# A change to a kernel

A Trainium2 kernel in raw Bass. Each change is traced through the code before it is run; then its result is given, and at the end why.

## The inputs

From the reference program:

~~~python
D_MODEL = 1024
BATCH = 1
SEQ = 128
DEPTH = 2
DEC_BATCH = 1
DEC_SEQ = 256
PAST_LEN = 128
GRID_W = 64
N_HEADS = 8
N_KV_HEADS = 4
HEAD_DIM = 64
KV_GROUP = N_HEADS // N_KV_HEADS
ROPE_THETA = 10000.0
Q_BLOCK = 128
ATTN_Q_W = N_HEADS * HEAD_DIM
ATTN_KV_W = N_KV_HEADS * HEAD_DIM
GMLP_GROUPS = 4
GMLP_CHUNK = 128
GMLP_GROUP_W = 128
GMLP_W = GMLP_GROUPS * GMLP_GROUP_W
DN_HEADS = 4
DN_DK = 128
DN_DV = 128
DN_W = DN_HEADS * DN_DV
DN_CHUNK = 64
CONV_K = 5
N_DIR = 2
N_BRANCH = 3
BRANCH_W = 512
IN_SIZES = (ATTN_Q_W, ATTN_KV_W, ATTN_KV_W, GMLP_W, GMLP_W, 3 * DN_W, N_DIR * DN_HEADS, N_DIR * DN_HEADS, DN_W, N_BRANCH * D_MODEL)
IN_W = sum(IN_SIZES)
FFN_DIM = 2816
N_EXPERTS = 8
TOP_K = 2
EXPERT_DIM = 1408
N_MOD = 6
EPS = 1e-6
kernel_name = 'hybrid_diffusion_prefix_trunk_step'
~~~

The reference program's inputs, by name, type and shape:

~~~text
x_prompt: float32 [1, 128, 1024]
x_sample: float32 [1, 256, 1024]
cache_attn_k: float32 [1, 2, 128, 4, 64]
cache_attn_v: float32 [1, 2, 128, 4, 64]
state_delta: float32 [1, 2, 2, 4, 128, 128]
c: float32 [1, 1024]
c_ctx: float32 [1024]
ada_w: float32 [2, 1024, 6144]
ada_b: float32 [2, 6144]
norms: float32 [2, 4, 1024]
w_in: float32 [2, 1024, 7184]
qk_norm: float32 [2, 2, 64]
gmlp_norm: float32 [2, 512]
gmlp_ws: float32 [2, 4, 128, 128]
gmlp_bs: float32 [2, 4, 128]
dn_conv: float32 [2, 5, 1536]
dn_a_log: float32 [2, 2, 4]
dn_dt_bias: float32 [2, 2, 4]
dn_norm: float32 [2, 128]
w_branch: float32 [2, 3, 512, 1024]
w_out: float32 [2, 1024, 1024]
ffn_w_gate: float32 [1, 1024, 2816]
ffn_w_up: float32 [1, 1024, 2816]
ffn_w_down: float32 [1, 2816, 1024]
moe_router: float32 [1, 1024, 8]
moe_w_gate: float32 [1, 8, 1024, 1408]
moe_w_up: float32 [1, 8, 1024, 1408]
moe_w_down: float32 [1, 8, 1408, 1024]
~~~

## The kernel

This version passes the check below. Parts that the changes do not touch are left out, as marked.

~~~python
import math
from contextlib import ExitStack
import numpy as np
import concourse.bass as bass
from concourse import mybir
F32 = mybir.dt.float32
F32R = mybir.dt.float32r
BF16 = mybir.dt.bfloat16
U32 = mybir.dt.uint32
I32 = mybir.dt.int32
ALU = mybir.AluOpType
ACT = mybir.ActivationFunctionType
AX = mybir.AxisListType
P = 128
D = 1024
KT = D // P
DEPTH = 2
CTX, LAT = 128, 256
TOK = CTX + LAT
NT = TOK // P
# ... lines 21 to 23 left out
CHUNK = 64
CONV_K = 5
FFN = 2816
NE, ED = 8, 1408
# ... lines 28 to 41 left out
    at = [expert_at(item, side) for item, side in BY_RANK]
# ... lines 43 to 68 left out
ADA_M, ADA_G = 32, 4
# ... lines 70 to 86 left out
TILE = ((0, 0), (1, 2), (2, 1))
TCOL = (0, LAT0, LAT0 + P)
# ... lines 89 to 125 left out
def build(nc, cst_d, x_prompt, x_sample, cache_k, cache_v, state_in, c, c_ctx, ada_w, ada_b, norms, w_in, qk_norm,
          gmlp_norm, gmlp_ws, gmlp_bs, dn_conv, dn_a_log, dn_dt_bias, dn_norm, w_branch, w_out, ffn_g, ffn_u, ffn_d,
          router, moe_g, moe_u, moe_d, xpark, y_prompt, y_sample, new_k, new_v, new_s):
    ctx = ExitStack()
    with ctx:
        def sb(name, n, dt=F32):
            return ctx.enter_context(nc.sbuf_tensor(name, [P, n], dt))
# ... lines 133 to 135 left out
        def sb_at(name, n):
            t = sb(name, n)
# ... lines 138 to 141 left out
        ring = sb_at("ring", NSLOT * SLOT)
        H = sb_at("hT", KT * TOK)
        GT = sb_at("gates", 24 * TOK)
        CV = sb_at("conv", 12 * COUT)
        KK_ = sb("ktok", NT * 512)
        OT = sb_at("oT", 12 * TOK)
        RX = sb_at("work", 10240)
        cst = sb("cst", NRES)
        lmask = sb("lmask", NMASK, BF16)
        rows = sb("rowsT", 64 + 96 + 24 + 120)
        modv = sb("modv", DEPTH * 96)
        sm = sb("small", SMALL)
        def v3(ap, a):
            return ap.rearrange("p (a b) -> p a b", a=a)
        hT, xt = v3(H[:, :], KT), v3(RX[:, 0:NT * D], NT)
# ... lines 157 to 166 left out
        ident, inclL, inclU, same, ones = (cst[:, i * P:(i + 1) * P] for i in range(5))
# ... lines 168 to 170 left out
        iota8 = cst[:, 773:773 + NE]
# ... lines 172 to 232 left out
        hT_hi = v3(upper("hT_hi", "work", 7168, KT * TOK)[:, :], KT)
        hT_lo = v3(upper("hT_lo", "hT", 0, KT * TOK)[:, :], KT)
        granules = upper("w_gran", "work", 3072, SLOT)[:, :].rearrange("p (g k n) -> p g k n", g=4, k=KT)
        ba_hi, ba_lo = (v3(x, KT) for x in (lambda b: (b[:, 0:P], b[:, P:2 * P]))(upper("ba_split", "oT", 4352, 2 * P)))
        hid_hi = v3(upper("hid_hi", "gates", 0, FG * TOK)[:, :], FG)
        hid_lo = v3(upper("hid_lo", "conv", 0, FG * TOK)[:, :], FG)
        hidf = v3(GT[:, FG * TOK:FG * TOK + 2 * TOK], 2)
        ada_buf = RX[:, 6144:7168]
        o_hi, o_lo = v3(upper("o_hi", "work", 1536, 12 * TOK)[:, :], 12), v3(upper("o_lo", "oT", 0, 12 * TOK)[:, :], 12)
        wb_hi = [v3(upper(n, w, f, 12 * 256)[:, :], 12) for n, w, f in (("wb_hi_a", "work", 7168), ("wb_hi_b", "hT", 0))]
        merged_hi, merged_lo = (v3(upper(n, w, f, KT * TOK)[:, :], KT) for n, w, f in (("merged_hi", "gates", 0), ("merged_lo", "conv", 1536)))
        wo_hi = (v3(upper("wo_hi_a", "hT", 0, 6 * 512)[:, :], 6), v3(upper("wo_hi_b", "gates", 3072, 2 * 512)[:, :], 2),
# ... lines 245 to 257 left out
        def kk(n):
            m_off[1] += n
            assert m_off[1] <= NT * 512
            return KK_[:, m_off[1] - n:m_off[1]]
# ... lines 262 to 266 left out
        side_y = gt(512)
        esel = v3(gt(NT * SLOTS), NT)
        route = gt(NROUTE)
# ... lines 270 to 276 stand in the diff
        own, own2, own3 = (v3(kk(NI * NE), NI) for _ in range(3))
        key, nrank, over, to_rest = (kk(NE) for _ in range(4))
        given = v3(kk(NE * 4), NE)
        looked = kk(NE * 4 * NE).rearrange("p (e a r) -> p e a r", e=NE, a=4)
        past = v3(kk(NT * NE), NT)
        it_e, it_lo = kk(NI), kk(NI)
        picks = tuple(v3(kk(NT * NE), NT) for _ in range(2))
        place2 = v3(kk(NT * 2), NT)
        row_of = kk(NT * 2).bitcast(U32)
        lrow = kk(TOK)
# ... lines 287 to 296 left out
        def set_end(units):
            return ADA_SET[units[-1]] + 1
# ... lines 299 to 304 left out
        beta, gg, t1, t2, beg, edec, eg = (v3(small(24), NT) for _ in range(7))
# ... lines 306 to 314 left out
        m8, i8, i8f = (stats[:, 24 * i:24 * (i + 1)] for i in range(3))
        oh0, oh1, comb = (v3(small(24), NT) for _ in range(3))
        scP = small(KT * (ADA_M + ADA_W - 2)).rearrange("p (k m) -> p k m", k=KT)
        baw = OT[:, 4224:4352]
# ... lines 319 to 325 stand in the diff
            return banks[:, 512 * b:512 * (b + 2)].rearrange("p (b n) -> p b n", b=2)[:, :, 0:w]
        s_slot = [sem(f"slot{i}_full") for i in range(NSLOT)]
        S = {n: sem(n) for n in PER}
        (cst_in, mask_in, rows_in, x_in, bf_ok, rt_mm, rt_ev, side_out, sc_ok, ada_mm, ada_ev, ada_t, ada_cp, mod_ok, lw_in, cache_in, parked,
         unparked, kv_out, st_out, st_in, y_out, gu_g, gu_u, gu_s, gu_f, gu_hi, gu_h, w_hi, w_lo, down_mm, rl_mm, rl_e, ht_mm, ht_ev, route_in,
         ots_full, mw_hi, mv_lo, th_mm, hh_ok, hl_ok, ga_lo, mg_mm, msg_ok, mh_ok, ga_mm, ga_ev, dn_mm, yt_ok,
         route_ok, s_zero, zero_out, rows0, rows1, rows2, xs_in, ys_out, y_a, y_s, xo_ev, sp_turn, act_step, dve_step, pool_step) = (sem(n) for n in (
            "cst_in mask_in rows_in x_in bf_ok rt_mm rt_ev side_out sc_ok ada_mm ada_ev ada_t ada_cp mod_ok lw_in cache_in parked "
            "unparked kv_out st_out st_in y_out gu_g gu_u gu_s gu_f gu_hi gu_h w_hi w_lo down_mm rl_mm rl_e ht_mm ht_ev route_in "
            "ots_full mw_hi mv_lo th_mm hh_ok hl_ok ga_lo mg_mm msg_ok mh_ok ga_mm ga_ev dn_mm yt_ok "
            "route_ok s_zero zero_out rows0 rows1 rows2 xs_in ys_out y_a y_s xo_ev sp_turn act_step dve_step pool_step").split())
# ... lines 337 to 343 left out
        side_mm, side_s, side_g, side_t, side_u, side_yt = gu_g, gu_s, gu_f, gu_u, gu_h, gu_hi
        gate_order, turns = [], []
        for v, (item_v, side_v) in enumerate(VISITS):
            if item_v is not None:
# ... lines 348 to 365 left out
        def side_done(s, j):
            return FG + slots.index((s, j)) + 1
# ... lines 368 to 373 left out
        def sides_before(v):
            return sum(s is not None for _, s in VISITS[:v])
# ... lines 376 to 387 left out
            def link(ins):
                n[0] += 1
                ins.then_inc(step, 1)
                eng.wait_ge(step, n[0])
# ... lines 392 to 396 left out
        for layer, at in enumerate(ADA_AT):
            for ada, first, last in (("", 0, 2), (0, 2, 3), (1, 3, 4), (2, 4, 7), ("d0", 7, 9), ("d1", 9, 14), ("oc", 14, 18), ("wo", 18, 20), ("nb", 0, 0)):
# ... lines 399 to 481 left out
        for v, (item_v, s) in enumerate(VISITS):
# ... lines 483 to 527 left out
        def parts_of(j):
            return range(len(M_PART[j]))
# ... lines 530 to 558 left out
        def m_upper(act, j, h, i):
            if h == 0:
                act.wait_ge(m_sem(j, visit_of(i)), m_full(j, visit_of(i)))
            nc.scalar.activation(m_half(w_upper[j % 2], j, h), m_half(m_place(j, visit_of(i)), j, h), ACT.Copy).then_inc(mw_hi, 1)
        def m_lower(eng, op, j, h, i, done):
            eng.wait_ge(mw_hi, M_IT * i + parts_to(j) + h + 1)
            op.tensor_tensor(m_half(m_place(j, visit_of(i), True), j, h), m_half(m_place(j, visit_of(i)), j, h), m_half(w_upper[j % 2], j, h).bitcast(F32),
                             ALU.subtract).then_inc(done, 1)
        def m_split(pe, j, h, i):
            pe.wait_ge(mv_lo, M_IT * i + parts_to(j) + h + 1)
# ... lines 569 to 580 left out
        def _(sp):
# ... lines 582 to 586 left out
            for u, (kind, *at) in enumerate(order):
# ... lines 588 to 599 left out
                if kind == "w" and at[1] == 9:
                    sp.wait_ge(s_zero, at[0] + 1)
                    sp.dma_start((xslots, yslots)[at[0]].rearrange("(i p) n -> p i n", p=P),
                                 RX[:, 6144:7168].unsqueeze(1).to_broadcast([P, NI, D])).then_inc(zero_out, 16)
# ... lines 604 to 629 left out
            def moe_load(e, j, v):
# ... lines 631 to 634 left out
                if j < M_GU:
                    n0 = 512 * (j // 2)
                    for g, w in enumerate((moe_g, moe_u)):
# ... lines 638 to 659 left out
            def place_free(v, j):
                v0, j0 = held_by[v, j]
                item, s = VISITS[v0]
                if item is None:
                    sp.wait_ge(side_mm, side_done(s, j0))
# ... lines 665 to 678 left out
            sp.wait_ge(route_ok, 5)
# ... lines 680 to 715 left out
        def _(pool):
            link = linker(pool, pool_step)
            def bc(ap, n):
                return ap.unsqueeze(2).to_broadcast([ap.shape[0], ap.shape[1], n])
# ... lines 720 to 729 left out
            for layer in range(DEPTH):
# ... lines 731 to 734 left out
                for dst, src in ((v3(baw, KT), w_in[layer, :, C_BA:C_BA + 16].rearrange("(k p) n -> p k n", p=P)),
                                 (ggain, gmlp_norm[layer].partition_broadcast(P)),
                                 (qkgain, qk_norm[layer].rearrange("a d -> (a d)").partition_broadcast(P)),
                                 (expa, dn_a_log[layer].rearrange("a d -> (a d)").partition_broadcast(P)),
                                 (dtb, dn_dt_bias[layer].rearrange("a d -> (a d)").partition_broadcast(P)),
# ... lines 740 to 746 stand in the diff
                def lower_block(i, m):
                    wait(pool, "w_up", layer, up_n(i, m) + 1)
                    nc.gpsimd.tensor_tensor(wblock(layer, i, m, True), wblock(layer, i, m), upper_block(layer, i, m).bitcast(F32),
                                            ALU.subtract).then_inc(S["p_lo"], 1)
# ... lines 751 to 767 left out
                for pair in range(3):
                    if pair:
                        wait(pool, "s_or", layer, 2 * pair)
                    for d in range(2):
                        t = TILE[pair][d]
                        h4 = slice(4 * d, 4 * d + 4)
                        nc.gpsimd.tensor_tensor(D_VU[d], vtok[:, t], bc(beta[:, t, h4], DK), ALU.mult)
                        link(nc.gpsimd.tensor_tensor(D_KW[d], ktok[:, t], bc(beg[:, t, h4], DK), ALU.mult))
                    for d in range(2):
                        wait(pool, "d_e", layer, 4 * pair + d + 1)
                        nc.gpsimd.tensor_tensor(D_M[d], D_M[d], bc(beta[:, TILE[pair][d], 4 * d:4 * d + 4], CHUNK),
# ... lines 779 to 783 left out
                    for s in range(1, LAST + 1):
                        for d in range(2):
# ... lines 786 to 789 left out
                            nc.gpsimd.tensor_tensor(D_C[d], D_M[d], lm[:, s, d].unsqueeze(1).to_broadcast([P, DNH, CHUNK]),
                                                    ALU.mult).then_inc(S["d_ct"], 1)
                    wait(pool, "d_uu", layer, 5 * pair + LAST)
                    for d in range(2):
                        t = TILE[pair][d]
                        nc.gpsimd.tensor_tensor(D_KD[d], ktok[:, t], bc(edec[:, t, 4 * d:4 * d + 4], DK), ALU.mult).then_inc(S["d_kd"], 1)
# ... lines 796 to 808 left out
            pool.wait_ge(route_ok, 6)
# ... lines 810 to 832 left out
        def _(pe):
            mm = nc.tensor.matmul
            def tr(out, in_):
                return nc.tensor.transpose(out, in_, ident)
# ... lines 837 to 843 left out
            def ada_quad(n, half, b):
# ... lines 845 to 850 left out
                for j in range(ADA_G):
                    k = ADA_G * half + j
                    last = mm(B[b][ADA_M * j:ADA_M * (j + 1), :], scP[:, k, ADA_W - 2 - 2 * c:ADA_W - 2 - 2 * c + ADA_M],
# ... lines 854 to 856 left out
            def ada_turn(units, b, buf):
                w = 2 * len(units)
                pe.wait_ge(ada_ev, set_end(units))
                for m in range(4):
                    last = mm(B[b][:, w * m:w * (m + 1)], buf[:, m * P:(m + 1) * P], ada_sel[:, 0:w], start=True, stop=True)
                last.then_inc(ada_t, 1)
# ... lines 863 to 866 left out
            def turn_x(layer, idx, between=None, ks=range(KT)):
                for k in ks:
                    if k == 4 and between:
                        between()
# ... lines 871 to 877 left out
            def gain_row(layer, a, g, half, b):
                for k in range(4):
                    last = mm(B[b][:, k * P:(k + 1) * P], mod[:, layer, a, 4 * half + k, g:g + 1].to_broadcast([P, P]), ident,
# ... lines 881 to 884 left out
            def feature_step(layer, n, i, m, k):
                out, hi, lo = feature_bank(n)[:, 0:TOK], upper_block(layer, i, m)[:, k], wblock(layer, i, m, True)[:, k]
# ... lines 887 to 927 left out
            for layer in range(DEPTH):
# ... lines 929 to 931 left out
                if layer == 0:
# ... lines 933 to 937 left out
                    pe.wait_ge(ada_cp, set_end(ADA_FIRST))
# ... lines 939 to 956 left out
                def row_sums():
                    pe.wait_ge(ada_cp, set_end(at["p"]))
# ... lines 959 to 979 left out
                for t in range(NT):
                    c0 = 32 * t
# ... lines 982 to 1101 left out
                for pair in range(3):
# ... lines 1103 to 1116 left out
                    for half, j0 in ((0, 4), (1, 0)):
                        for d in range(2):
                            for h in range(DNH):
                                for c in range(2):
                                    c0 = TCOL[TILE[pair][d]] + CHUNK * c
# ... lines 1122 to 1124 left out
                    if dn_ada:
                        ada_turn(dn_ada, 0, dn_rows)
                        pe.wait_ge(ada_cp, set_end(dn_ada))
# ... lines 1128 to 1209 left out
                for m in range(8):
                    if m == 1:
                        pe.wait_ge(ada_cp, set_end(at["oc"]))
# ... lines 1213 to 1218 left out
                    for b in range(3):
                        out = B[2 + 3 * (m % 2) + b][:, 0:TOK]
# ... lines 1221 to 1241 left out
                for t in range(NT):
                    if t == NT - 1:
                        pe.wait_ge(ada_cp, set_end(at["wo"]))
# ... lines 1245 to 1266 left out
                ada_quads(at["nb"], 7)
                turn_x(layer, 1)
                ada_turn(at["nb"], 7, ada_buf)
# ... lines 1270 to 1279 left out
                def gate_up(j, it=None):
                    first = 2 * j + (2 * FF_LOOP * it if it is not None else 0)
                    parts = [(v3(hi, KT), v3(lo, KT)) for _, hi, lo in ff_parts(j)]
                    for n in range(4):
# ... lines 1284 to 1290 left out
                        split_product(B[2 * g + r][:, 0:TOK], lambda k: hi[:, k, r * P:(r + 1) * P],
                                      lambda k: lo[:, k, r * P:(r + 1) * P], hT_hi, hT_lo, KT,
                                      h_ready if (j, r, g) == (0, 0, 0) and it is None else None).then_inc(done, 1)
                if layer == 0:
                    gate_up(0)
                    pe.wait_ge(mod_ok, 4)
                    pe.wait_ge(ada_cp, set_end(at["nb"]))
# ... lines 1298 to 1305 left out
                    for u in range(FF_DN):
# ... lines 1307 to 1309 left out
                        (_, hi, lo), = ff_parts(j)
# ... lines 1311 to 1322 left out
                                last.then_inc(S["y_mm"], 1)
                        if u < FF_DN - 1:
                            last.then_inc(down_mm, 1)
# ... lines 1326 to 1332 stand in the diff
                        for k in range(4):
                            last = tr(B[H_BANK[n]][:, k * P:(k + 1) * P], hT[:, 4 * half + k, t * P:(t + 1) * P])
                        last.then_inc(ht_mm, 1)
# ... lines 1336 to 1342 stand in the diff
                            pe.wait_ge(ada_cp, set_end(at["nb"]))
# ... lines 1344 to 1354 stand in the diff
                            for t in range(NT):
                                last = mm(B[4 + half][:, (m % 4) * P:(m % 4 + 1) * P], h2tok[:, t, m * P:(m + 1) * P], esel[:, t],
                                          start=t == 0, stop=t == NT - 1)
# ... lines 1358 to 1363 left out
                    pe.wait_ge(route_ok, 4)
                    gather(0)
                    gather(1)
                    def product(outs, j, h, v, x_hi, x_lo, n_k):
                        hi, lo = m_view(w_upper[j % 2], j), m_view(m_place(j, v, True), j)
                        for q in m_tiles(j, h):
                            k = m_first(j) + q
                            for g, out in enumerate(outs):
                                mm(out, x_hi[:, k], hi[:, q, g], start=k == 0, stop=False)
                                mm(out, x_hi[:, k], lo[:, q, g], start=False, stop=False)
                            for g, out in enumerate(outs):
                                last = mm(out, x_lo[:, k], hi[:, q, g], start=False, stop=k == n_k - 1)
                        return last
                    def side_slot(v, j):
# ... lines 1378 to 1394 left out
                        last.then_inc(side_mm, 1)
                    def side_turn(s, b):
                        pe.wait_ge(side_g, gated(s, b))
                        for m in range(2):
                            part = CH[0] if P * m >= side_cols(b, 1) else slice(0, P)
                            n = part.stop
                            last = nc.tensor.transpose(side_bank(s)[:, P * m:P * m + n], side_h[s % 2][part, P * m:P * (m + 1)], ident[part, 0:n])
# ... lines 1402 to 1417 left out
                    def main_slot(j, i):
                        outs = [B[x][:, 0:b_width(j // 2)] for x in GU_BANK[j // 2]] if j < M_GU else [B[x][:, :] for x in OUT_BANK]
                        x_hi, x_lo, n_k, done = (xg_hi, xg_lo, KT, mg_mm) if j < M_GU else (ehid_hi, ehid_lo, FE, dn_mm)
                        for h in parts_of(j):
# ... lines 1422 to 1489 left out
                    for v, (item_v, side_v) in enumerate(VISITS):
                        if item_v is not None and side_v is not None:
                            pair_visit(item_v, v)
                        elif item_v is not None:
                            main_visit(item_v, v)
                    pe.wait_ge(route_ok, 5)
# ... lines 1496 to 1505 left out
        def _(act):
# ... lines 1507 to 1525 left out
            def h_upper(layer, idx, split=True, between=None):
                act.wait_ge(mod_ok, 4 * layer + 2 * idx + 1)
                for k in range(0, KT, 2):
# ... lines 1529 to 1535 left out
                    if split:
                        for i, made in enumerate(("h_a", "h_d")):
                            wait(act, made, layer, 4 * idx + k // 2 + 1)
                            copy(hT_hi[:, k + i], hT[:, k + i]).then_inc(S["h_hi"], 1)
# ... lines 1540 to 1561 left out
            for layer in range(DEPTH):
# ... lines 1563 to 1575 left out
                else:
                    upper_w(layer, 0, 0)
                    h_upper(layer, 0)
                    act.wait_ge(ada_cp, set_end(ADA_AT[0]["n4"]))
                for m in range(1, 4):
                    upper_w(layer, 0, m)
                act.wait_ge(lw_in, 16 * (7 + 6 * layer))
                copy(ba_hi, v3(baw, KT)).then_inc(S["w_up"], 1)
                wait(act, "pads", layer, 1)
                for j in range(12):
                    wait(act, "proj_mm", layer, j + 1)
                    copy(pre[:, j, 2:2 + CTX], feature_bank(j)[:, 0:CTX])
                    copy(pre[:, j, CTX + 6:CTX + 6 + LAT], feature_bank(j)[:, CTX:TOK]).then_inc(S["proj_ev"], 1)
# ... lines 1589 to 1592 left out
                copy(baT, feature_bank(T_BA)[0:16, 0:TOK]).then_inc(S["proj_ev"], 1)
# ... lines 1594 to 1624 left out
                act.wait_ge(lw_in, 16 * (7 + 6 * layer))
# ... lines 1626 to 1666 left out
                for i in range(n_at + 4):
                    if i < n_at:
                        t, j = divmod(i, 4)
                        w = P if t == 0 else TOK
# ... lines 1671 to 1680 left out
                    if 1 <= i <= n_at:
                        j = i - 1
                        w = P if j < 4 else TOK
# ... lines 1684 to 1692 left out
                def gates_of(pair, spot):
                    while ngate[0] < filled(pair, spot):
                        evac(T_G + ngate[0], gates[:, ngate[0]], width=TOK)
# ... lines 1696 to 1779 left out
                ada_copy(at["nb"], 7, ada_buf)
                x_root(layer, 1, 2)
                def silu(idx, r, later):
# ... lines 1783 to 1785 left out
                    go(sgb[:, r], B[r][:, 0:TOK], ACT.Silu).then_inc(gu_s, 1)
                if layer == 0:
# ... lines 1788 to 1805 left out
                    y_root(layer, 1, 2)
                    x_root(1, 0, 1)
                    ada_copy(at["n4"], 7, ada_buf)
# ... lines 1809 to 1817 stand in the diff
                    def gathered(i):
                        for half in range(2):
                            act.wait_ge(ga_mm, 2 * i + half + 1)
# ... lines 1821 to 1829 left out
                    def ahead(j, h, i):
                        j2, i2 = (j + 2, i) if j + 2 < M_GU + M_DN else (j + 2 - M_GU - M_DN, i + 1)
                        m_used(act, j, next((x for x in parts_of(j) if m_end(j2, h) <= m_end(j, x)), m_last(j)), i)
                        m_upper(act, j2, h, i2)
# ... lines 1834 to 1840 left out
                    def side_silu(s, b):
                        act.wait_ge(side_mm, side_done(s, 2 * b + 1))
# ... lines 1843 to 1852 left out
                    def side_outs(s):
                        act.wait_ge(side_mm, side_done(s, M_GU + M_DN - 1))
# ... lines 1855 to 1857 left out
                    def pair_upper(i, v):
                        a, c = VISITS[v][1], VISITS[v + 1][1]
                        def ahead_of(j):
                            j2 = (j + 2) % (M_GU + M_DN)
                            for h in parts_of(j2):
# ... lines 1863 to 1902 left out
                    def item_upper(i, last, v=None):
# ... lines 1904 to 1918 left out
                        for j in range(M_GU, M_GU + 2):
                            for h in parts_of(j + 2):
# ... lines 1921 to 1924 left out
                        if not last:
                            for j in (M_GU + 2, M_GU + 3):
                                for h in parts_of(j + 2 - M_GU - M_DN):
                                    ahead(j, h, i)
                        for half in range(2):
                            out_half(half, i)
                    for j in range(2):
                        for h in parts_of(j):
                            m_upper(act, j, h, 0)
                    gathered(0)
                    for v, (item_v, side_v) in enumerate(VISITS):
                        if item_v is not None and side_v is not None:
                            pair_upper(item_v, v)
                        elif item_v is not None:
                            item_upper(item_v, False, v)
                    act.wait_ge(route_ok, 5)
# ... lines 1941 to 1946 left out
            for q, b in enumerate((0, 1, 5, 7)):
                wait(act, "gr_mm", DEPTH - 1, 4 + q + 1)
                copy(grow[:, q // 2, 512 * (q % 2):512 * (q % 2 + 1)], B[b][:, :]).then_inc(S["gr_ev"], 1)
            def scaled(t):
                act.wait_ge(moved[t], 64)
                go(yrow[0][:, t], yrow[0][:, t], ACT.Copy, scale=m8[:, 8 * t:8 * t + 1]).then_inc(y_a, 1)
# ... lines 1953 to 1963 left out
        def _(dve):
# ... lines 1965 to 1972 left out
            def bc(ap, n):
                return ap.unsqueeze(2).to_broadcast([ap.shape[0], ap.shape[1], n])
            v.memset(scP, 0.0).then_inc(rt_ev, 1)
            for i, (lo, n) in enumerate(((0, 64), (64, 96), (160, 24), (184, 120))):
# ... lines 1977 to 1979 left out
            def ada_take(units, b):
                n_u = len(units)
                layer, i0 = divmod(units[0], ADA_U)
                dve.wait_ge(ada_t, set_end(units))
                dst = mod[:, layer].rearrange("p a k s -> p (a k) s")[:, 4 * i0:4 * (i0 + n_u)].rearrange("p (u m) s -> p u m s", u=n_u)
                bias = adab[:, layer, 4 * i0:4 * (i0 + n_u)].rearrange("p (u m) -> p u m", u=n_u).unsqueeze(3).to_broadcast([P, n_u, 4, 2])
                v.tensor_tensor(dst, B[b][:, 0:8 * n_u].rearrange("p (m u s) -> p u m s", m=4, u=n_u), bias, ALU.add).then_inc(ada_cp, 1)
                for i in [i0 + u for u in range(n_u) if i0 + u in ADA_DONE]:
                    dve.wait_ge(ada_cp, set_end(units))
                    a, g = ADA_DONE[i]
                    m = mod[:, layer, a]
                    if a in (1, 4):
                        link(v.tensor_scalar(m, m, 1.0, None, ALU.add))
                    v.tensor_tensor(m, m, bc(nrmT[:, layer, g], 2), ALU.mult).then_inc(mod_ok, 1)
            def add_step(layer, idx, t):
                wait(dve, "y_rt", layer, NT * idx + t + 1)
                link(v.reciprocal(yss[:, t:t + 1], yss[:, t:t + 1]))
                link(v.scalar_tensor_tensor(steps[idx][t], y_of(t), yss[:, t:t + 1], gain_rows[idx][:, 0 if t == 0 else 1], ALU.mult, ALU.mult))
                v.tensor_tensor(xt[:, t], xt[:, t], steps[idx][t], ALU.add).then_inc(S["xk"], 1)
            def x_diag(layer, idx, t):
                wait(dve, "x_rt", layer, NT * idx + t + 1)
                link(v.reciprocal(xss[:, t:t + 1], xss[:, t:t + 1]))
                v.tensor_scalar(diag[:, t], ident, xss[:, t:t + 1], None, ALU.mult).then_inc(S["x_dg"], 1)
            def h_lower(layer, idx, split=True, between=None):
                def lower_h(k):
                    wait(dve, "h_hi", layer, KT * idx + k + 1)
                    v.tensor_tensor(hT_lo[:, k], hT[:, k], hT_hi[:, k].bitcast(F32), ALU.subtract).then_inc(S["h_v"], 1)
                dve.wait_ge(mod_ok, 4 * layer + 2 * idx + 1)
                for k in range(1, KT, 2):
                    wait(dve, "xt_p", layer, KT * idx + k + 1)
                    for s, lo, hi in SEG:
                        last = v.tensor_scalar(hT[:, k, lo:hi], B[T_BANK[k % 4]][:, lo:hi], mod[:, layer, 3 * idx + 1, k, s:s + 1],
                                               mod[:, layer, 3 * idx, k, s:s + 1], ALU.mult, ALU.add)
# ... lines 2013 to 2017 left out
                    if k == 1 and between:
                        between()
                if split:
                    lower_h(KT - 1)
            for layer in range(DEPTH):
# ... lines 2023 to 2034 left out
                if layer == 0:
                    h_lower(layer, 0, between=lambda: lower_block(0, 0))
# ... lines 2037 to 2042 left out
                for j in range(12):
# ... lines 2044 to 2046 left out
                    for k in range(1, CONV_K):
                        ins = v.scalar_tensor_tensor(cv[:, j], pre[:, j, k:k + COUT], w[:, k:k + 1], cv[:, j], ALU.mult, ALU.add)
# ... lines 2049 to 2061 left out
                v.reciprocal(dsq[:, 0:2], dsq[:, 0:2]).then_inc(S["qkn"], 1)
# ... lines 2063 to 2068 left out
                dve.wait_ge(lw_in, 16 * (7 + 6 * layer))
                note(v.tensor_tensor(t1, ba[:, :, 8:16], dtb.unsqueeze(1).to_broadcast([P, NT, 8]), ALU.add), "ba_v", layer, 1)
                wait(dve, "a_sq", layer, 1)
                v.tensor_reduce(ass, asq.rearrange("p t (h d) -> p (t h) d", d=HD), AX.X, ALU.add).then_inc(S["a_ss"], 1)
                wait(dve, "ba_l", layer, 1)
                link(v.scalar_tensor_tensor(gg, t1, 0.0, t2, ALU.max, ALU.add))
                link(v.scalar_tensor_tensor(gg, gg, -1.0, expa.unsqueeze(1).to_broadcast([P, NT, 8]), ALU.mult, ALU.mult))
# ... lines 2076 to 2078 left out
                link(v.reciprocal(ass, ass))
                qk = qkv[:, :, 0:768].rearrange("p t (h d) -> p t h d", d=HD)
                link(v.tensor_tensor(qk, qk, v3(ass, NT).unsqueeze(3).to_broadcast([P, NT, 12, HD]), ALU.mult))
# ... lines 2082 to 2122 left out
                for i in range(n_at + 3):
                    if i < n_at:
# ... lines 2125 to 2128 left out
                        v.tensor_reduce(anm[:, 2 * i:2 * i + 2], two(2 + 2 * (i % 2), w), AX.X, ALU.max, negate=True).then_inc(S["at_m"], 1)
                    if i >= 6 and i % 4 == 2:
# ... lines 2131 to 2135 left out
                        v.tensor_tensor(v3(otok, 8), v3(B[t % 2][:, :], 8), bc(rinv, HD), ALU.mult).then_inc(S["at_n"], 1)
# ... lines 2137 to 2139 left out
                for pair in range(3):
# ... lines 2141 to 2171 left out
                    for c in range(2):
                        last = v.tensor_tensor(D_T[c], D_T[c], eye, ALU.add)
# ... lines 2174 to 2176 left out
                    for s in range(1, LAST + 1):
                        wait(dve, "d_uu", layer, 5 * pair + s)
                        for d in range(2):
                            last = v.tensor_tensor(D_U[d], D_U[d], lane_bank(4, d), ALU.add)
                        note(last, "d_tu", layer, 9 * pair + 2 * s - 1)
                        if s < LAST:
                            wait(dve, "d_tt", layer, 4 * pair + s)
                            for c in range(2):
                                last = v.tensor_tensor(D_T[c], D_T[c], lane_bank(3, c), ALU.add)
                            note(last, "d_tu", layer, 9 * pair + 2 * s)
                        lower_gates(splits_by(pair, f"u{s}"))
                    for step in range(2):
# ... lines 2189 to 2199 left out
                        for d in range(2):
                            e4 = egl[:, TILE[pair][d], rows_of[d].start // CHUNK, 4 * d:4 * d + 4]
                            last = v.tensor_tensor(state[:, d], state[:, d], bc(e4, DK), ALU.mult)
                        link(last)
                        wait(dve, "s_z", layer, n + 1)
                        for d in range(2):
                            last = v.tensor_tensor(state[:, d], state[:, d], v3(B[4 + 3 * d][:, :], 4), ALU.add)
# ... lines 2207 to 2210 left out
                    for d in range(2):
# ... lines 2212 to 2214 left out
                        else:
                            ins = v.tensor_tensor(osum[:, t], B[3 + 3 * d][:, :], osum[:, t], ALU.add)
                        note(ins, "s_or", layer, 2 * pair + d + 1)
                wait(dve, "oc_sq", layer, 1)
                v.tensor_reduce(oss, RX[:, 0:1536].rearrange("p (n e) -> p n e", e=DK), AX.X, ALU.add).then_inc(S["oc_v"], 1)
                wait(dve, "oc_sq", layer, 2)
                link(v.reciprocal(oss, oss))
                o12 = OT[:, 3072:4608].rearrange("p (n e) -> p n e", e=DK)
                link(v.tensor_tensor(o12, o12, bc(oss, DK), ALU.mult))
                link(v.tensor_tensor(o12, o12, dngain[:, :].unsqueeze(1).to_broadcast([P, 12, DK]), ALU.mult))
# ... lines 2225 to 2238 left out
                def merge(m):
                    if m % 2 == 0:
                        wait(dve, "gsig", layer, m // 2 + 1)
                    for b in range(3):
                        wait(dve, "br_mm", layer, 3 * m + b + 1)
                        last = v.tensor_tensor(btmp[b], B[2 + 3 * (m % 2) + b][:, 0:TOK], gates[:, 8 * b + m], ALU.mult)
                    link(last)
                    link(v.tensor_tensor(btmp[0], btmp[0], btmp[1], ALU.add))
                    note(v.tensor_tensor(merged[:, m], btmp[0], btmp[2], ALU.add), "br_ev", layer, m + 1)
# ... lines 2248 to 2274 left out
                def lower_parts(j, it=None, only=slice(0, 2)):
                    for g, (raw, hi, lo) in list(enumerate(ff_parts(j)))[only]:
# ... lines 2277 to 2286 left out
                def hidden(idx, r):
# ... lines 2288 to 2290 left out
                    v.tensor_tensor(hidf[:, r], B[2 + r][:, 0:TOK], sgb[:, r], ALU.mult).then_inc(gu_f, 1)
# ... lines 2292 to 2299 left out
                if layer == 0:
                    h_lower(layer, 1)
                    ada_take(at["nb"], 7)
# ... lines 2303 to 2314 left out
                    x_diag(1, 0, 0)
                    add_step(layer, 1, 2)
                    x_diag(1, 0, 1)
# ... lines 2318 to 2327 stand in the diff
                    idx = i8.bitcast(U32)
                    for t in range(NT):
                        link(v.max(m8[:, 8 * t:8 * t + 8], lg[:, t]))
                        link(v.max_index(idx[:, 8 * t:8 * t + 8], m8[:, 8 * t:8 * t + 8], lg[:, t]))
# ... lines 2332 to 2343 stand in the diff
                    v.tensor_tensor(esel, slot1.unsqueeze(1).to_broadcast([P, NT, SLOTS]), bc(rank[:, :, 0], SLOTS),
                                    ALU.is_equal).then_inc(route_ok, 1)
                    link(v.tensor_copy(cnt, B[6][:, 56:64]))
                    def choose_items():
                        link(v.scalar_tensor_tensor(key, cnt, float(NE), iota8, ALU.mult, ALU.subtract))
                        link(v.tensor_scalar(key[:, 0:1], key[:, 0:1], float(2 * NE * TOK), None, ALU.add))
                        link(v.tensor_tensor(tri8, key.unsqueeze(1).to_broadcast([P, NE, NE]), bc(key, NE), ALU.is_gt))
                        link(v.tensor_reduce(nrank, tri8, AX.X, ALU.add))
                        link(v.tensor_tensor(tri8, iota8.unsqueeze(1).to_broadcast([P, NE, NE]), bc(nrank, NE), ALU.is_equal))
                        for a in range(4):
                            last = v.tensor_tensor(looked[:, :, a], tri8, by_rank[:, a].unsqueeze(1).to_broadcast([P, NE, NE]), ALU.mult)
                        link(last)
                        link(v.tensor_reduce(given, looked, AX.X, ALU.add))
                        link(v.tensor_tensor(over, cnt, given[:, :, 2], ALU.subtract))
                        link(v.tensor_scalar(nit, over, 0.0, None, ALU.is_gt))
                        link(v.scalar_tensor_tensor(nit, over, float(SLOTS), nit, ALU.is_gt, ALU.add))
                        link(v.tensor_tensor(tri8, before, nit.unsqueeze(1).to_broadcast([P, NE, NE]), ALU.mult))
# ... lines 2361 to 2366 stand in the diff
                        link(v.tensor_tensor(own2, hi, bc(item, NE), ALU.is_gt))
                        link(v.tensor_tensor(own, own, own2, ALU.mult))
                        link(v.tensor_tensor(own, own, own3, ALU.add))
                        link(v.tensor_tensor(own2, own, iota8.unsqueeze(1).to_broadcast([P, NI, NE]), ALU.mult))
                        link(v.tensor_reduce(it_e, own2, AX.X, ALU.add))
                        v.tensor_copy(table[:, 0:NI], it_e)
# ... lines 2373 to 2382 stand in the diff
                        at, first, room, jump, rest = (x.unsqueeze(1).to_broadcast([P, NT, NE])
                                                       for x in (*(given[:, :, a] for a in range(4)), to_rest))
                        link(v.tensor_tensor(ranked, rank, first, ALU.add))
                        link(v.scalar_tensor_tensor(past, rank, float(SLOTS), jump, ALU.is_gt, ALU.mult))
                        link(v.tensor_tensor(ranked, ranked, past, ALU.add))
                        link(v.tensor_tensor(past, rank, room, ALU.is_gt))
                        link(v.tensor_tensor(past, past, rest, ALU.mult))
                        link(v.tensor_tensor(ranked, ranked, past, ALU.add))
                        for pk in picks:
                            last = v.tensor_tensor(pk, pk, ranked, ALU.mult)
                        link(last)
                        for j, pk in enumerate(picks):
# ... lines 2395 to 2402 stand in the diff
                        ks = slice(4 * half, 4 * half + 4)
                        v.tensor_tensor(xg_lo[:, ks], v3(B[4 + half][:, :], 4), xg_hi[:, ks].bitcast(F32),
                                        ALU.subtract).then_inc(ga_lo, 1)
# ... lines 2406 to 2418 left out
                        v.tensor_tensor(ehid_lo[:, ks], v3(B[TURN_BANK[b]][:, 0:n * P], n), ehid_hi[:, ks].bitcast(F32),
                                        ALU.subtract).then_inc(hl_ok, 1)
                    def hidden_gate(b, i):
# ... lines 2422 to 2434 stand in the diff
                            hidden_gate(b, i)
                            half_lower(2 * b + 3, 1, i)
                        lower(M_GU, i)
                        hidden_lower(M_BLK - 2, i)
                        hidden_gate(M_BLK - 1, i)
                        half_lower(M_GU + 1, 0, i)
                        hidden_lower(M_BLK - 1, i)
                        half_lower(M_GU + 1, 1, i)
                        n_item, n_side = following(v_) if v_ is not None else (i + 1, None)
                        gathered(n_item)
                        for j in (M_GU + 2, M_GU + 3):
                            lower(j, i)
                        if not last:
                            for j in range(2):
                                lower(j, i + 1, n_side)
                    def pair_lower(i, v_):
                        a, c = VISITS[v_][1], VISITS[v_ + 1][1]
                        side_gate(a, 0)
                        lower(2, i, a)
                        hidden_gate(0, i)
                        side_gate(a, 1)
                        lower(3, i, a)
                        side_gate(c, 0)
                        hidden_lower(0, i)
                        lower(4, i, a)
                        hidden_gate(1, i)
                        side_gate(a, 2)
                        lower(5, i, a)
                        side_gate(c, 1)
                        hidden_lower(1, i)
                        lower(6, i, a)
                        hidden_gate(2, i)
                        lower(7, i, a)
                        side_gate(c, 2)
                        hidden_lower(2, i)
                        lower(8, i, a)
                        n_item, n_side = following(v_)
                        gathered(n_item)
# ... lines 2473 to 2491 stand in the diff
                    item_lower(last_item, True)
                    break
            def y_sum(t):
                dve.wait_ge(y_a, t + 1)
                v.scalar_tensor_tensor(yrow[0][:, t], yrow[1][:, t], m8[:, 8 * t + 1:8 * t + 2], yrow[0][:, t],
                                       ALU.mult, ALU.add).then_inc(y_s, 1)
            def y_add(t):
                wait(dve, "y_rt", DEPTH - 1, NT + t + 1)
                wait(dve, "gr_ev", DEPTH - 1, 8)
                link(v.reciprocal(vss[:, t:t + 1], vss[:, t:t + 1]))
                link(v.scalar_tensor_tensor(yrow[0][:, t], yrow[0][:, t], vss[:, t:t + 1], grow[:, 0 if t == 0 else 1], ALU.mult, ALU.mult))
                v.tensor_tensor(yrow[0][:, t], yrow[0][:, t], xt[:, t], ALU.add).then_inc(xo_ev, 1)
# ... lines 2504 to 2513 left out
def kernel(**inputs):
# ... lines 2515 to 2523 left out
    args.append(nc.dram_tensor("xpark", (P, KT * TOK), F32, kind="Internal").ap())
    for i, shape in enumerate(_OUTS):
# ... lines 2526 to 2528 left out
    return tuple(r.results[0][f"out_{i}"] for i in range(len(_OUTS)))
~~~

## The check

Each version is built for the chip and then run in the instruction-level simulator with its race detector on. The run must end, and the outputs must be finite and agree with the reference within bounds. A version can fail by a data race, a semaphore race, a deadlock, NaN or inf, wrong values, a read of memory that it has not written, or a refusal by the build. The simulator fills memory that was never written with NaN and refuses most reads of bytes that still belong to an earlier tile.

## Change 1, to the kernel above

~~~diff
--- before.py
+++ after.py
@@ -270,7 +270,9 @@
         tri, slot1 = route[:, 0:P], route[:, P:2 * P]
         before, item = v3(route[:, 2 * P:2 * P + NE * NE], NE), route[:, 2 * P + NE * NE:2 * P + NE * NE + NI]
         by_rank = v3(route[:, 2 * P + NE * NE + NI:NROUTE], 4)
-        sel2 = tuple(kk(NT * NE).rearrange("p (t e) -> p t e", t=NT) for _ in range(2))
+        selz, ranked_at = kk((NT + 1) * NE), kk(NT * NE)
+        sel2 = v3(selz[:, 0:NT * NE], NT), v3(ranked_at, NT)
+        quarter_sum = kk(NE)
         rank = v3(kk(NT * NE), NT)
         cnt, nit, e_lo, e_hi = (kk(NE) for _ in range(4))
         tri8 = v3(kk(NE * NE), NE)
@@ -319,7 +321,7 @@
         baT = KK_[0:16, 1024:1024 + TOK]
         dngain = sb("dngain", DK)
         diag = v3(sb("diag", TOK)[:, :], NT)
-        rtw = sb("routerw", KT * NE)
+        rtw = sb("routerw", KT * NE + ADA_M - NE)
         banks = ctx.enter_context(nc.psum_tensor("bank", [P, 8 * 512], F32))
         B = [banks[:, 512 * i:512 * (i + 1)] for i in range(8)]
         def two(b, w):
@@ -740,7 +742,8 @@
                                  (dngain[:, :], dn_norm[layer].partition_broadcast(P))):
                     pool.dma_start(dst, src).then_inc(lw_in, 16)
                 if layer == 0:
-                    pool.dma_start(v3(rtw[:, :], KT), router[0].rearrange("(k p) n -> p k n", p=P)).then_inc(lw_in, 16)
+                    link(nc.gpsimd.memset(rtw[:, KT * NE:], 0.0))
+                    pool.dma_start(v3(rtw[:, 0:KT * NE], KT), router[0].rearrange("(k p) n -> p k n", p=P)).then_inc(lw_in, 16)
                 pool.dma_start(wsraw, gmlp_ws[layer].rearrange("g q r -> q g r")).then_inc(cache_in, 16)
                 pool.dma_start(kcache, cache_k[0, layer].rearrange("t h d -> t (h d)")).then_inc(cache_in, 16)
                 pool.dma_start(vcache, cache_v[0, layer].rearrange("t h d -> t (h d)")).then_inc(cache_in, 16)
@@ -1326,7 +1329,7 @@
                 else:
                     for k in range(KT):
                         wait(pe, "h_d" if k % 2 else "h_a", layer, 4 + k // 2 + 1)
-                        last = mm(B[6][0:NE, 0:TOK], v3(rtw[:, :], KT)[:, k], hT[:, k], start=k == 0, stop=k == KT - 1)
+                        last = mm(B[6][ADA_M * (k % 4):ADA_M * (k % 4 + 1), 0:TOK], rtw[:, NE * k:NE * k + ADA_M], hT[:, k], start=k < 4, stop=k >= 4)
                     last.then_inc(rl_mm, 1)
                     def turn_h(n):
                         t, half = divmod(n, 2)
@@ -1336,7 +1339,7 @@
                     turn_h(0)
                     pe.wait_ge(route_ok, 1)
                     for t in range(NT):
-                        last = mm(B[6][:, TOK + NE * t:TOK + NE * (t + 1)], lrow[0:NE, t * P:(t + 1) * P], ident[0:NE, 0:NE], start=True, stop=True)
+                        last = mm(B[6][:, TOK + NE * t:TOK + NE * (t + 1)], lrow[:, t * P:(t + 1) * P], quarter_sum, start=True, stop=True)
                     last.then_inc(rl_mm, 1)
                     for n in range(1, 2 * NT):
                         if n == 2 * NT - 1:
@@ -1344,11 +1347,9 @@
                         turn_h(n)
                     pe.wait_ge(route_ok, 3)
                     pe.wait_ge(route_in, 16)
-                    for t in range(NT + 1):
-                        c0 = 32 + NE * t
-                        for a in range(min(t + 1, NT)):
-                            last = mm(B[6][:, c0:c0 + NE], tri if a == t else ones, sel2[0][:, a], start=a == 0,
-                                      stop=a == min(t, NT - 1))
+                    mm(B[6][:, 32:64], tri, selz, start=True, stop=False)
+                    for t in range(1, NT + 1):
+                        last = mm(B[6][:, 32 + NE * t:64], ones, selz[:, 0:NE * (NT + 1 - t)], start=False, stop=t == NT)
                     last.then_inc(rl_mm, 1)
                     def gather(half):
                         for m in range(4 * half, 4 * half + 4):
@@ -1809,9 +1810,14 @@
                     x_root(1, 0, 2)
                 else:
                     h_upper(layer, 1, False)
+                    act.wait_ge(ada_t, set_end(at["nb"]))
+                    for h in parts_of(0):
+                        m_upper(act, 0, h, 0)
+                    m_upper(act, 1, 0, 0)
                     act.wait_ge(ht_mm, 2 * NT)
                     for n in range(2 * NT):
                         copy(h2tok[:, n // 2, 512 * (n % 2):512 * (n % 2 + 1)], B[H_BANK[n]][:, :]).then_inc(ht_ev, 1)
+                    m_upper(act, 1, 1, 0)
                     act.wait_ge(route_ok, 2)
                     go(m8[:, 1::8], m8[:, 1::8], ACT.Exp).then_inc(rl_e, 1)
                     go(vss, vss, ACT.Copy).then_inc(ys_out, 1)
@@ -2318,10 +2324,17 @@
                     x_diag(1, 0, 2)
                     ada_take(at["n4"], 7)
                 else:
+                    def half_lower(j, h, i, s=None):
+                        if s is not None and h == 0:
+                            dve.wait_ge(side_mm, side_done(s, j))
+                        m_lower(dve, v, j, h, i, mv_lo)
                     h_lower(layer, 1, False)
                     ada_take(at["nb"], 7)
+                    v.tensor_reduce(quarter_sum, ident.rearrange("p (g r) -> p r g", g=4)[:, 0:NE], AX.X, ALU.add)
+                    v.tensor_scalar(selz[:, NT * NE:], iota8, 0.0, None, ALU.mult)
+                    half_lower(0, 0, 0)
                     dve.wait_ge(rl_mm, 1)
-                    v.tensor_copy(lrow[0:NE], B[6][0:NE, 0:TOK]).then_inc(route_ok, 1)
+                    v.tensor_copy(lrow, B[6][:, 0:TOK]).then_inc(route_ok, 1)
                     dve.wait_ge(rl_mm, 2)
                     lg = v3(t1.rearrange("p t n -> p (t n)"), NT)
                     link(v.tensor_copy(lg, v3(B[6][:, TOK:TOK + NT * NE], NT)))
@@ -2332,12 +2345,11 @@
                     link(v.tensor_copy(i8f, idx))
                     v.tensor_tensor(m8[:, 1::8], m8[:, 1::8], m8[:, 0::8], ALU.subtract).then_inc(route_ok, 1)
                     sel, ranked = sel2
-                    for t in range(NT):
-                        for j, pk in enumerate(picks):
-                            c0 = 8 * t + j
-                            last = v.tensor_scalar(pk[:, t], iota8, i8f[:, c0:c0 + 1], None, ALU.is_equal)
+                    for j, pk in enumerate(picks):
+                        last = v.tensor_tensor(pk, iota8.unsqueeze(1).to_broadcast([P, NT, NE]), bc(i8f[:, j::8], NE), ALU.is_equal)
                     link(last)
                     v.tensor_tensor(sel, *picks, ALU.add).then_inc(route_ok, 1)
+                    half_lower(0, 1, 0)
                     dve.wait_ge(rl_mm, 3)
                     dve.wait_ge(route_ok, 3)
                     link(v.tensor_tensor(rank, v3(B[6][:, 32:56], NT), sel, ALU.mult))
@@ -2361,6 +2373,7 @@
                         link(v.tensor_reduce(e_lo, tri8, AX.X, ALU.add))
                         link(v.tensor_scalar(e_lo, e_lo, float(N_FIX), None, ALU.add))
                         link(v.tensor_tensor(e_hi, e_lo, nit, ALU.add))
+                    def fill_table():
                         at, lo, hi = (x.unsqueeze(1).to_broadcast([P, NI, NE]) for x in (given[:, :, 0], e_lo, e_hi))
                         v.tensor_tensor(own, lo, bc(item, NE), ALU.is_le)
                         v.tensor_tensor(own3, at, bc(item, NE), ALU.is_equal)
@@ -2373,10 +2386,6 @@
                         v.tensor_copy(table[:, NI:NI + 1], e_hi[:, NE - 1:NE])
                         v.tensor_scalar(table[:, NI + 1:NI + 2], e_hi[:, NE - 1:NE], 1.0, None, ALU.subtract).then_inc(route_ok, 1)
                     def place_rows():
-                        dve.wait_ge(rl_e, 1)
-                        link(v.tensor_scalar(m8[:, 0::8], m8[:, 1::8], 1.0, None, ALU.add))
-                        link(v.reciprocal(m8[:, 0::8], m8[:, 0::8]))
-                        link(v.tensor_tensor(m8[:, 1::8], m8[:, 1::8], m8[:, 0::8], ALU.mult))
                         link(v.scalar_tensor_tensor(to_rest, e_lo, float(SLOTS), given[:, :, 2], ALU.mult, ALU.subtract))
                         link(v.scalar_tensor_tensor(to_rest, to_rest, -1.0, given[:, :, 1], ALU.add, ALU.subtract))
                         link(v.tensor_tensor(to_rest, to_rest, given[:, :, 3], ALU.subtract))
@@ -2395,8 +2404,15 @@
                             last = v.tensor_reduce(place2[:, :, j], pk, AX.X, ALU.add)
                         link(last)
                         v.tensor_copy(row_of, place2.rearrange("p t j -> p (t j)")).then_inc(route_ok, 1)
-                    def lower(j, i, s=None):
+                    def weights():
+                        dve.wait_ge(rl_e, 1)
+                        link(v.tensor_scalar(m8[:, 0::8], m8[:, 1::8], 1.0, None, ALU.add))
+                        link(v.reciprocal(m8[:, 0::8], m8[:, 0::8]))
+                        link(v.tensor_tensor(m8[:, 1::8], m8[:, 1::8], m8[:, 0::8], ALU.mult))
+                    def lower(j, i, s=None, between=None):
                         for h in parts_of(j):
+                            if h and between is not None:
+                                between()
                             half_lower(j, h, i, s)
                     def gathered_half(i, half):
                         dve.wait_ge(ga_ev, 2 * i + half + 1)
@@ -2422,13 +2438,9 @@
                         n = b_width(b)
                         dve.wait_ge(msg_ok, M_BLK * i + b + 1)
                         v.tensor_tensor(ehid[:, 0:n], B[GU_BANK[b][1]][:, 0:n], esg[:, 0:n], ALU.mult).then_inc(mh_ok, 1)
-                    def half_lower(j, h, i, s=None):
-                        if s is not None and h == 0:
-                            dve.wait_ge(side_mm, side_done(s, j))
-                        m_lower(dve, v, j, h, i, mv_lo)
-                    def item_lower(i, last, v_=None):
+                    def item_lower(i, last, v_=None, between=None):
                         for b in range(M_BLK - 1):
-                            lower(2 * b + 2, i)
+                            lower(2 * b + 2, i, between=None if b else between)
                             if b:
                                 hidden_lower(b - 1, i)
                             half_lower(2 * b + 3, 0, i)
@@ -2473,19 +2485,19 @@
                         lower(9, i, a)
                         for j in range(2):
                             lower(j, i + 1, n_side)
-                    half_lower(0, 0, 0)
-                    half_lower(0, 1, 0)
+                    half_lower(0, 2, 0)
+                    choose_items()
                     gathered_half(0, 0)
-                    half_lower(0, 2, 0)
+                    half_lower(1, 0, 0)
                     gathered_half(0, 1)
-                    lower(1, 0)
-                    choose_items()
-                    place_rows()
+                    half_lower(1, 1, 0)
+                    fill_table()
                     for v_, (item_v, side_v) in enumerate(VISITS):
                         if item_v is not None and side_v is not None:
                             pair_lower(item_v, v_)
                         elif item_v is not None:
-                            item_lower(item_v, False, v_)
+                            item_lower(item_v, False, v_, None if v_ else place_rows)
+                    weights()
                     last_item = dve.value_load(table[0:1, NI + 1:NI + 2], min_val=N_FIX - 1, max_val=MAX_ITEMS - 1)
                     with dve.Fori(FIRST, last_item) as i:
                         item_lower(i, False)
~~~

### Trace

1. The hunks in order.
 - (a) `sel2` becomes `selz` (32 columns) plus `ranked_at` (24). `quarter_sum` (8) is new.
 - (b) `rtw` grows from 64 to 88 columns.
 - (c) Pool zeroes `rtw[:, 64:]` and loads the first 64 columns.
 - (d) Router matmuls write four 32-partition quadrants of bank 6.
 - (e) The logit turn uses all of `lrow` against `quarter_sum`.
 - (f) The rank matmuls become four wide ones on bank 6 columns 32:64.
 - (g) ACT issues the uppers of chunks 0 and 1 early, behind `ada_t`.
 - (h) DVE defines `half_lower` earlier, fills `quarter_sum` and the zero block, and lowers (0,0) early.
 - (i) `picks` are built by one op each, and (0,1) is lowered after them.
 - (j) `fill_table` and `weights` split off.
 - (k) `between` is added to `lower` and `item_lower`.
 - (l) The DVE sequence before and after the visits is reordered.

2. Space for (a) and (b). The `kk` growth is 56+8-48 = 16 columns against an asserted 1536. The printed `kk` requests add to 972 + 26·NI. An NI of 14, for example, gives 1336. NI and lines 287 to 296 are left out, so the total cannot be closed. `rtw` adds 96 bytes per partition.

3. Does the router slice run off `rtw`? For k=0 the columns are 0:32, for k=4 they are 32:64, and for k=7 they are 56:88, exactly the new width. The pad is written by `link(nc.gpsimd.memset(rtw[:, KT * NE:], 0.0))`. The link waits for completion before Pool issues the router DMA, which carries the same single `lw_in` increment as before. A reader ordered after that DMA is therefore ordered after the pad.

4. Do the quadrants spoil each other's written bits? Matmul k writes partitions 32·(k%4) onward with `start=k < 4`. So k=0..3 each clear one quadrant and k=4..7 add to it. The Trainium skill's PSUM page gives the zero region on trn2 as bank × written quadrants, so the start of k=1 does not clear quadrant 0. Each operand has K=128, so these are column tiles and not different row tiles. Rows 8..31 of each quadrant hold finite products with neighbouring weights, or zeros from the pad.

5. Does the fold remove those rows? `ident.rearrange("p (g r) -> p r g", g=4)[:, 0:NE]` has r of 32. Its sum over g is 1 where p%32 == r and r < 8. Then `lrow` [128,128] transposed against `quarter_sum` [128,8] gives the four-quarter sum for expert e. All 128 rows of `lrow` come from `v.tensor_copy(lrow, B[6][:, 0:TOK])`, and all were written by matmuls. The unwanted rows meet zeros and are finite.

6. Who orders `quarter_sum` for PE? It has no increment of its own. The later DVE copy into `lrow` increments `route_ok` to 1, and PE waits for 1. The skill's PSUM page calls the VectorE queue strict FIFO, with an engine-attached update firing on completion. The zero block of `selz` is covered likewise by `route_ok` 3. Its value is iota8·0, which is finite.

7. The rank sums, NT=3. The first matmul covers columns 32:64 with tri × [s0,s1,s2,0] and starts the group. t=1 adds ones × [s0,s1,s2] at 40:64, t=2 adds [s0,s1] at 48:64, and t=3 adds [s0] at 56:64. Block 2 becomes tri·s2 + ones·(s1+s0), and block 3 becomes ones·(s0+s1+s2). These equal the removed loops. The earlier contents of those columns were copied before `route_ok` 1, and the turned logits at 384:408 before 2. PE starts after 3.

8. Picks: `i8f[:, j::8]` over 24 columns yields 3 columns, broadcast to [P,3,8] against iota in the same shape. This is the same comparison as the six old ops. The preceding copy to `i8f` is linked, so no stale read is left.

9. Chunk order. ACT issues (0, all parts), (1,0), the h2tok copies, then (1,1). DVE lowers (0,0), (0,1), (0,2), (1,0), (1,1). Each `m_lower` waits on a cumulative `mw_hi`, and both orders are monotone, so the counts name the right parts. The old pre-loop named parts 0..2 of chunk 0, and the passing item loop lowers odd chunks as parts 0 and 1.

10. Could the early ACT work close a cycle? ACT waits for `ada_t` at the nb set. PE issues that turn after `ada_quads` and `turn_x`, fed by ACT's earlier `ada_copy`. ACT then waits for the weight loads of item 0. Lines 604 to 629 of the loader are left out, so any new dependence there is unseen. DVE's (0,0) needs only that ACT work, then produces `route_ok` 1, which frees PE's later turns, and ACT's `ht_mm` wait follows. No printed edge returns. Because PE completes in order, `ada_t` also shows that the PE reads in `turn_x` and of `ada_buf` are finished before the upper buffers are overwritten. The placement of `w_upper` itself is left out.

11. `route_ok` counts: lrow 1, differences 2, sel 3, esel 4, `fill_table` 5, `place_rows` 6. That order is kept, so SP, PE and ACT waiting for 5 and Pool waiting for 6 meet the intended producers.

12. Is `place_rows` called exactly once? It runs through `item_lower` only when `v_` is 0, so visit 0 must be item-only. Lowering chunk 0 of item 0 with no `side_mm` wait in the passing code implies visit 0 has no side. `between` runs for every h ≥ 1 of chunk 2, so three parts there would run it twice and multiply `picks` twice. Chunk 0 has three parts, and the length of `M_PART[2]` is left out. This stays a risk that the printed lines do not settle. Nothing printed overwrites `rank`, `given` or `e_lo` before that call, and the links inside are kept.

13. `weights` moved with its `rl_e` wait. Does ACT's `scaled` read `m8` too early? It waits for `moved[t]` at 64. Gathering final rows needs the output of the last item. That output needs DVE lowers issued after `weights`, whose ops are linked. The Pool lines between are left out, but this chain orders the write before the read. `y_sum` is on DVE itself.

14. `choose_items` now precedes `gathered_half`. Its read of `cnt` was already taken from bank 6 directly after esel. Expert products need `ga_lo` from the later halves, so PE does not reach that bank early through them. `fill_table` reads only linked results.

15. Forecast: no certain fault. The leading possible ones are the part count of chunk 2 and the unseen placement of `w_upper`. The riskiest new access is the early overwrite of the upper buffers, closed as far as printed by `act.wait_ge(ada_t, set_end(at["nb"]))`. A pass is expected.

Verdict before the run: it passes the check (chance of passing: 77 in 100).

### Result

The version read memory that it had not written, or went out of bounds.

~~~text
RuntimeError: Attempt to read data for sbuf tensor ring (id: 6) accessed memory that's potentially conflicting with
  - ring_split_49 (line 141, 
~~~

## Trying a fix

The message, cut after "line 141,", says that a read through `ring` touched bytes held by the overlapping tensor `ring_split_49`. No step found the cause. ACT now issues `m_upper` for item 0's chunks 0 and 1 before and after the `h2tok` copies. The old `for j in range(2)` loop before `gathered(0)` still issues all of them again. Between the two, `half_lower(0, 0, 0)` and its followers read the raw weights and write the lower parts, likely in place through `ring_split_*` tensors. The loop then reads those bytes through `ring`, rewrites `w_upper` and counts `mw_hi` twice. A repair must issue each part once; removing the loop keeps the early issue. `between` has the same possible slip: three parts in chunk 2 would call `place_rows` twice, so it is bound to part 1.

~~~diff
--- before.py
+++ after.py
@@ -1935,7 +1935,4 @@
                         for half in range(2):
                             out_half(half, i)
-                    for j in range(2):
-                        for h in parts_of(j):
-                            m_upper(act, j, h, 0)
                     gathered(0)
                     for v, (item_v, side_v) in enumerate(VISITS):
@@ -2412,5 +2409,5 @@
                     def lower(j, i, s=None, between=None):
                         for h in parts_of(j):
-                            if h and between is not None:
+                            if h == 1 and between is not None:
                                 between()
                             half_lower(j, h, i, s)
~~~

Each part of chunks 0 and 1 is now raised once, and `mw_hi` again stands for the part that each `m_lower` names, so no late ACT read meets lowered bytes. The early calls cover all of chunk 0 and parts 0 and 1 of chunk 1, as DVE does. If chunk 1 had a third part, its count would be missing. The unseen placement of `w_upper` against the routing buffers, and the loader's order, remain the main risks. A pass is more likely than not. Chance of passing: 80 in 100.

The patched version passed the check.

The pass confirms that removing the repeated loop cures the fault; the early uppers stay, nothing of the change is given up, and the patched version was not run on a chip. The edit to `h == 1` was not tested alone. It guesses at the left-out length of `M_PART[2]`: with two parts it changes nothing, with three it keeps `place_rows` to one call. The definitions of `m_place` and `w_upper` are left out, so that `m_lower` writes over its raw input is inferred from the message, which sets a read through `ring` against `ring_split_49`.

## Why change 1 failed

The check's own rule decides: the simulator refuses most reads of bytes that still belong to an earlier tile, and this read through `ring` of bytes held by `ring_split_49` is one of them. Before the change, one loop issued each first upper, and `m_lower` waited on `mw_hi` before overwriting its input, as far as the message shows.

A chip would be harmed, by the code (not run): the second pass could copy residuals into `w_upper` in place of weights, and the surplus increments could let chunk 2's lower pass its wait early.

The trace in hindsight. Step 9 went wrong. It said "ACT issues (0, all parts), (1,0), the h2tok copies, then (1,1)" and ended ACT's list there, as if the early calls had replaced the old ones; no hunk of change 1 removes the loop before `gathered(0)`. The DVE half of the move did take out its old `half_lower(0, 1, 0)` and `lower(1, 0)`, so the two sides no longer matched. Counting `mw_hi` would have shown it: likely ten increments for five parts, so the conclusion that "the counts name the right parts" was false.

Step 10 tested the early work for a cycle and for buffers overwritten, but not for a repeat of it. Step 15's "no certain fault" falls with step 9, and so does its choice of the riskiest access. The possible second run of `place_rows` raised in step 12 is ruled out in the patched version by `h == 1`; the pass does not show whether it could have happened. The column total in step 2 recounts correctly.

To carry over. When a change issues semaphore-counted work earlier, find every old call of that work on each engine and check that it was removed, and count the increments per part; a repeat after an overlaid consumer write reads the wrong bytes.
